# A change to a kernel

A Trainium2 kernel in raw Bass. Each change is traced through the code before it is run; then its result is given, and at the end why.

## The inputs

From the reference program:

~~~python
D_MODEL = 1024
BATCH = 1
SEQ = 256
DEPTH = 2
HEAD_DIM = 64
N_HEADS_A = 4
N_HEADS_B = 6
N_HEADS_C = 6
WIDTH_A = N_HEADS_A * HEAD_DIM
WIDTH_B = N_HEADS_B * HEAD_DIM
WIDTH_C = N_HEADS_C * HEAD_DIM
MIX_WIDTH = WIDTH_A + WIDTH_B + WIDTH_C
DIFF_DIM = HEAD_DIM // 2
ROPE_THETA = 500000.0
ROPE_FRACTION = 4
Q_BLOCK = 128
DILATED_CONFIGS = ((128, 1), (512, 4), (2048, 16))
SW_BLOCK = 64
GRID_W = 64
NA_ROWS_MAX = 8
NA_COLS = 16
D_FF_DENSE = 2816
N_EXPERTS = 8
TOP_K = 2
D_FF_EXPERT = 3584
N_DENSE = (DEPTH + 1) // 2
N_MOE = DEPTH // 2
DEEPNORM_ALPHA = (2 * DEPTH) ** 0.25
DEEPNORM_BETA = (8 * DEPTH) ** -0.25
LN_EPS = 1e-5
NEG = -1e30
kernel_name = 'hybrid_diff_dilated_natten_moe_encoder'
_drawn_inputs = setup_inputs
def setup_inputs(seed: int = 0) -> dict:
    key = jax.random.key(seed)
    ks = jax.random.split(key, 18)
    D = D_MODEL
    f32 = jnp.float32
    def nrm(k, shape, scale):
        return jax.random.normal(k, shape, f32) * scale
    col_scale = np.ones(3 * MIX_WIDTH, np.float32)
    off = 0
    for w in (WIDTH_A, WIDTH_B, WIDTH_C):
        col_scale[off + 2 * w: off + 3 * w] = DEEPNORM_BETA
        off += 3 * w
    return {
        'x': nrm(ks[0], (BATCH, SEQ, D), 1.0),
        'w_in': nrm(ks[1], (DEPTH, D, 3 * MIX_WIDTH), D ** -0.5) * jnp.asarray(col_scale),
        'w_out': nrm(ks[2], (DEPTH, MIX_WIDTH, D), MIX_WIDTH ** -0.5 * DEEPNORM_BETA),
        'beta_mix': 1.0 + nrm(ks[3], (DEPTH, MIX_WIDTH), 0.02),
        'diff_lambda': nrm(ks[4], (DEPTH, 4, DIFF_DIM), 0.1),
        'diff_norm_g': 1.0 + nrm(ks[5], (DEPTH, HEAD_DIM), 0.02),
        'na_rpb': nrm(ks[6], (DEPTH, N_HEADS_C, 2 * NA_ROWS_MAX - 1, 2 * NA_COLS - 1), 0.02),
        'ln1_g': 1.0 + nrm(ks[7], (DEPTH, D), 0.02),
        'ln1_b': nrm(ks[8], (DEPTH, D), 0.02),
        'ln2_g': 1.0 + nrm(ks[9], (DEPTH, D), 0.02),
        'ln2_b': nrm(ks[10], (DEPTH, D), 0.02),
        'ffn_w_gate': nrm(ks[11], (N_DENSE, D, D_FF_DENSE), D ** -0.5),
        'ffn_w_up': nrm(ks[12], (N_DENSE, D, D_FF_DENSE), D ** -0.5),
        'ffn_w_down': nrm(ks[13], (N_DENSE, D_FF_DENSE, D), D_FF_DENSE ** -0.5 * DEEPNORM_BETA),
        'moe_w_router': nrm(ks[14], (N_MOE, D, N_EXPERTS), D ** -0.5),
        'moe_w_gate': nrm(ks[15], (N_MOE, N_EXPERTS, D, D_FF_EXPERT), D ** -0.5),
        'moe_w_up': nrm(ks[16], (N_MOE, N_EXPERTS, D, D_FF_EXPERT), D ** -0.5),
        'moe_w_down': nrm(ks[17], (N_MOE, N_EXPERTS, D_FF_EXPERT, D), D_FF_EXPERT ** -0.5 * DEEPNORM_BETA),
    }
def setup_inputs(seed=0):
    import zlib
    import numpy as np
    out = dict(_drawn_inputs(seed))
    spreads = {}
    factors = {'beta_mix': 7.239, 'diff_lambda': 3.895, 'diff_norm_g': 8.0, 'na_rpb': 64.0}
    for name, (base, spread) in spreads.items():
        noise = np.random.default_rng([zlib.crc32(name.encode()), seed]).standard_normal(out[name].shape)
        drawn = base * np.exp(spread * noise) if base else spread * noise
        out[name] = __import__('jax').numpy.asarray(drawn.astype(out[name].dtype))
    for name, factor in factors.items():
        out[name] = (out[name] * factor).astype(out[name].dtype)
    return out
~~~

## The kernel

This version passes the check below. Parts that the changes do not touch are left out, as marked.

~~~python
from contextlib import ExitStack
import math
import numpy as np
import concourse.bass as bass
from concourse import mybir
P = 128
D = 1024
SEQ = 256
NT = SEQ // P
KT = D // P
DEPTH = 2
HD = 64
HA, HB, HC = 4, 6, 6
WA, WB, WC = HA * HD, HB * HD, HC * HD
# ... lines 15 to 18 left out
F_DENSE, F_EXP, NE = 2816, 3584, 8
# ... lines 20 to 25 left out
CW = 512
# ... lines 27 to 31 left out
AX = mybir.AxisListType
# ... lines 33 to 38 left out
NR = 6
NH = 3
# ... lines 41 to 45 left out
FFN_W = [CW] * (F_DENSE // CW) + [F_DENSE % CW]
# ... lines 47 to 52 left out
MOE_W = [CW] * (F_EXP // CW)
MOE_COL = [2] * len(MOE_W)
U_MOE = 2 * sum(MOE_COL) + F_EXP // 256
NF = F_EXP // P
# ... lines 57 to 61 left out
def interleaved(n_l, n_s):
# ... lines 63 to 66 left out
    order, done, pause = [], 0, False
# ... lines 68 to 82 left out
NCH = len(MOE_W)
TRIO, PAIR, REST = interleaved(2, 3), interleaved(1, 1), interleaved(0, 1)
U_TRIO, U_PAIR, U_REST = len(TRIO), len(PAIR), len(REST)
DUMMY = NE
AT_KEY, AT_LARGE, AT_TRIO, AT_PAIR, AT_REST = 24, 48, 49, 50, 51
# ... lines 88 to 95 left out
def load_order(units):
    large = [u for u, unit in enumerate(units) if unit[0] == "L"]
    free_at = {u: large[o - AHEAD] if o >= AHEAD else o - AHEAD for o, u in enumerate(large)}
    return sorted(range(len(units)), key=lambda u: (free_at.get(u, u), u))
# ... lines 100 to 115 left out
def shape_table():
# ... lines 117 to 138 left out
    for name, rot in (("a", DIFF // 4), ("b", HD // 4)):
        inv = (np.float32(500000.0) ** (-np.arange(0, rot, 2, dtype=np.float32) / np.float32(rot))).astype(np.float32)
        ang = (np.arange(SEQ, dtype=np.float32)[:, None] * inv[None, :]).astype(np.float32)
# ... lines 142 to 147 left out
def encoder(nc, x, w_in, w_out, beta_mix, diff_lambda, diff_norm_g, na_rpb, ln1_g, ln1_b, ln2_g, ln2_b,
            ffn_w_gate, ffn_w_up, ffn_w_down, moe_w_router, moe_w_gate, moe_w_up, moe_w_down, table, out):
    ctx = ExitStack()
    with ctx:
        def sb(name, shape, dt=F32, scope=None):
            return (scope or ctx).enter_context(nc.sbuf_tensor(name, shape, dt))
        def sem(name):
            return ctx.enter_context(nc.semaphore(name))
        raw = sb("raw", [P, NR, UNIT])
# ... lines 157 to 167 stand in the diff
        stats = sb("stats", [P, NT, 12])
        mean_var = sb("mean_var", [P, NT, 2])
        var_eps = sb("var_eps", [P, NT])
        rstd = sb("rstd", [P, NT])
        lam_prod = sb("lam_prod", [P, 2, DIFF])
        lam_sum = sb("lam_sum", [P, 2])
# ... lines 174 to 176 left out
        with ExitStack() as s:
            proj = sb("proj", [P, NT, QKV], scope=s)
            qk_hi = sb("qk_hi", [P, 2 * KT, SEQ], F32R, scope=s)
            qk_lo = sb("qk_lo", [P, 2 * KT, SEQ], F32R, scope=s)
            bias_c = sb("bias_c", [P, HC, 6, GRID_W], scope=s)
            soft = sb("soft", [P, 12 * SEQ], scope=s)
            score = soft[:, 0:4 * SEQ].rearrange("p (a b c) -> p a b c", b=2, c=SEQ)
            prob = soft[:, 4 * SEQ:8 * SEQ].rearrange("p (a b c) -> p a b c", b=2, c=SEQ)
# ... lines 185 to 201 left out
        with ExitStack() as s:
            hT_hi = sb("hT_hi", [P, F_EXP // P, SEQ], F32R, scope=s)
            hT_lo = sb("hT_lo", [P, F_EXP // P, SEQ], F32R, scope=s)
            xs = sb("xs", [P, KT, SMALL], scope=s)
            xg = sb("xg", [P, D // 4], scope=s)
            hs = sb("hs", [P, NF, SMALL], scope=s)
# ... lines 208 to 213 stand in the diff
            comb = sb("comb", [P, NT, NE + 1], scope=s)
            key = sb("key", [P, NT, NE + 1], scope=s)
            work = sb("work", [P, WORK_W], I32, scope=s)
            logit = sb("logit", [P, NT, NE], scope=s)
            rank = sb("rank", [P, NT, NE], scope=s)
            first = sb("first", [P, NT, NE], scope=s)
# ... lines 220 to 222 left out
            gate = sb("gate", [P, 3, NT], scope=s)
# ... lines 224 to 227 left out
            large = sb("large", [P, NE], scope=s)
# ... lines 229 to 234 left out
        bank = ctx.enter_context(nc.psum_tensor("bank", [P, 8, CW], F32))
# ... lines 236 to 242 left out
        ident = const("ident")
# ... lines 244 to 248 left out
        hi_done = sem("hi_done")
        lo_done = sem("lo_done")
        unit_used = sem("unit_used")
# ... lines 252 to 286 left out
        var_ready = sem("var_ready")
        rstd_ready = sem("rstd_ready")
        ln_done = sem("ln_done")
        ln_half = sem("ln_half")
        silu_done = sem("silu_done")
        hid_done = sem("hid_done")
# ... lines 293 to 299 stand in the diff
        logit_psum = sem("logit_psum")
        chosen_ready = sem("chosen_ready")
        diff_ready = sem("diff_ready")
        diff_exped = sem("diff_exped")
        count_psum = sem("count_psum")
# ... lines 305 to 307 left out
        first_hi = sem("first_hi")
# ... lines 309 to 327 left out
        added = sem("added")
        dve_step = sem("dve_step")
        out_done = sem("out_done")
        def small_out(units):
            return 2 if units is REST else 6
        def large_before(units):
            return [sum(1 for unit in units[0:u] if unit[0] == "L") for u in range(len(units))]
        def scatter_units(units, i):
            end = units.index(("S", i, "down", N_DOWN - 1, 0))
            spots = [u for u in range(end + 1, len(units)) if units[u][0] == "L" and units[u][2:4] != ("down", N_DOWN - 2)]
# ... lines 338 to 343 stand in the diff
            return first | {units.index(("S", i, "down", GATHER_AT, 0)): i + 1 for i in range(n_s - 1)}
        def additions(units):
            adds = []
            for u, (who, i, kind, c, part) in enumerate(units):
                if who == "L" and kind == "down" and c >= N_DOWN - 2:
                    adds += [(u, 1, "L", i, 2 * (c - N_DOWN + 2) + h) for h in range(2)]
                if who == "S" and kind == "down" and c == N_DOWN - 1:
                    adds += [(spot + 1, 0, "S", i, q) for spot, quarters in scatter_units(units, i) for q in quarters]
            return [(u, who, i, q) for u, _, who, i, q in sorted(adds, key=lambda a: a[0:2])]
        def added_at(units, who, i, q):
            return [a[1:] for a in additions(units)].index((who, i, q)) + 1
        def ffn_units(w_col):
            return [(c, kind, part, n) for c, n in enumerate(w_col) for kind in ("gate", "up") for part in range(n)]
        SEGMENTS = [("a", 0), ("a", 1), ("b", 0), ("b", 1), ("c", 0), ("c", 1)]
        GROUPS = []
        for seg, (kind, qt) in enumerate(SEGMENTS):
# ... lines 360 to 418 left out
        def _(sp):
            def load_tokens(tt):
                sp.dma_start(xtok[:, tt, :], x[0, tt * P:(tt + 1) * P, :]).then_inc(x_in[tt], 16)
            def load(n, src, free=None, first=True):
                if free is not None:
                    sp.wait_ge(*free)
                elif n >= NR:
                    sp.wait_ge(lo_done, n - NR + 1)
                k = src.shape[1]
                to = raw[:, n % NR, :].rearrange("p (k n) -> p k n", k=k)
                if n in (BASE_IN[0], BASE_MOE) and first:
                    sp.dma_start(to[:, 0:k // 2, :], src[:, 0:k // 2, :]).then_inc(first_in, 16)
                    sp.dma_start(to[:, k // 2:, :], src[:, k // 2:, :]).then_inc(raw_in[n % NR], 16)
                else:
                    sp.dma_start(to, src).then_inc(raw_in[n % NR], 16)
# ... lines 434 to 463 left out
            def expert_loads(units, order, e_large, e_small, off, off_l, again=None):
# ... lines 465 to 475 left out
                for j, u in enumerate(order):
                    who, i, kind, c, part = units[u]
                    if (who, i) not in experts:
                        at = sp.snap(e_large + i if who == "L" else e_small + i)
# ... lines 480 to 511 left out
            sp.wait_ge(unit_used, sp.snap(n_trio * U_TRIO + n_pair * U_PAIR + n_rest * U_REST + (BASE_MOE + LAST_LOAD_USED)))
# ... lines 513 to 587 left out
        def _(act):
# ... lines 589 to 603 left out
            def transposed(rnd, tt):
                for half in range(2):
                    g = 2 * tt + half
                    act.wait_ge(t_psum, 4 * rnd + g + 1)
                    nc.scalar.activation(xT_hi[:, 4 * half:4 * half + 4, tt * P:(tt + 1) * P],
                                         bank[:, FFN_BANKS[g], :].rearrange("p (k t) -> p k t", t=P), ACT.Copy).then_inc(t_hi, 1)
            def qk_group(l, k):
                act.wait_ge(qk_psum, 8 * l + k + 1)
                nc.scalar.activation(qk_part(qk_hi, k), qk_psum_part(k), ACT.Copy).then_inc(qk_hi_in, 1)
            def merged_group(l, m):
                act.wait_ge(m_psum, N_MERGED * l + m + 1)
                nc.scalar.activation(merged_part(qk_hi, m), merged_psum_part(m), ACT.Copy).then_inc(m_hi, 1)
            def proj_copy(l, u, tt):
# ... lines 617 to 619 left out
                else:
                    act.wait_ge(unit_used, BASE_IN[l] + u + 1)
                nc.scalar.activation(proj[:, tt, j * CW:(j + 1) * CW], bank[:, 6 + tt, :],
                                     ACT.Copy).then_inc(proj_in, 1)
            def exps(l, a):
# ... lines 625 to 629 left out
                for i in range(2):
                    at = sum_column(kind, heads, i)
# ... lines 632 to 637 left out
            def prob_copy(l, a):
# ... lines 639 to 643 left out
                nc.scalar.activation(probT[:, ga % 2, 0:n, :], bank[:, 4, 0:n * P].rearrange("p (n q) -> p n q", q=P),
                                     ACT.Copy).then_inc(p_in, 1)
# ... lines 646 to 649 left out
            def hidden_hi(c, w, cb, tts, off_c=0):
                act.wait_ge(h_psum, cb + c + 1 + off_c)
# ... lines 652 to 657 left out
            def gate_up(ub, w, w_col, cb, tts, split, off=0, off_c=0):
                cols = ffn_units(w_col)
                for u, (c, kind, part, parts) in enumerate(cols):
                    n = ub + u
                    if kind == "gate" and part == parts - 1:
                        act.wait_ge(unit_used, n + 1 + off)
                        if cb + c > 0:
                            act.wait_ge(h_psum, cb + c + off_c)
                        for tt in tts:
                            ins = nc.scalar.activation(hid[:, tt, 0:w[c]], bank[:, GATE + tt, 0:w[c]], ACT.Silu)
                        ins.then_inc(silu_done, 1)
# ... lines 669 to 735 left out
            def large_split(at, load, o, off, use):
                n, m = BASE_MOE + load[at[o]], BASE_MOE + o
                if o == 0 and at is LARGE_AT["trio"]:
                    act.wait_ge(unit_used, m - NH + 1)
# ... lines 740 to 744 left out
                if o >= NH:
                    act.wait_ge(unit_used, BASE_MOE + at[o - NH] + 1 + off)
                elif at is LARGE_AT["trio"]:
                    act.wait_ge(unit_used, m - NH + 1)
                else:
                    act.wait_ge(unit_used, BASE_MOE + off)
                nc.scalar.activation(w_hi[:, m % NH, :], raw[:, n % NR, :], ACT.Copy).then_inc(hi_done, 1)
            def gathered_rows(item):
                act.wait_ge(rows_psum, item + 1)
                nc.scalar.activation(xg[:], bank[:, 5, 0:D // 4], ACT.Copy).then_inc(rows_in, 1)
            def gathered(item):
                act.wait_ge(gather_psum, item + 1)
                nc.scalar.activation(xs[:].rearrange("p (g a) j -> p a g j", a=2),
                                     bank[:, 5, D // 4:D // 2].rearrange("p (a g j) -> p a g j", a=2, j=SMALL),
                                     ACT.Copy).then_inc(g_in, 1)
            def small_half(c, kind, cs, used):
                act.wait_ge(unit_used, used)
                if kind == "up":
                    act.wait_ge(s_gate_pair, cs + (c + 1))
                elif c > 1:
                    act.wait_ge(s_up_pair, cs + (c - 1))
                nc.scalar.activation(hid_s[P // 2:P, c % 2, :], bank[P // 2:P, 6 if kind == "gate" else 7, :],
                                     ACT.Copy).then_inc(s_half, 1)
            def small_gate(c, cs):
                act.wait_ge(s_gate, cs + (c + 1))
                nc.scalar.activation(hid_s[0:SMALL, c % 2, :], hid_s[0:SMALL, c % 2, :], ACT.Silu).then_inc(s_silu, 1)
            def small_hidden(c, cs):
                act.wait_ge(s_psum, cs + (c + 1))
# ... lines 773 to 788 stand in the diff
            def run_units(units, at, load, off, use, large, small):
                fix = act.snap if units is not TRIO else int
                for o in range(min(AHEAD, len(at))):
                    large_split(at, load, o, off, use)
                gathers = gathers_behind(units)
                if -1 in gathers:
                    gathered_rows(fix(small + gathers[-1]))
                    gathered(fix(small + gathers[-1]))
                for u, (who, i, kind, c, part) in enumerate(units):
# ... lines 798 to 811 stand in the diff
                        small_outputs(units, off + (n + 1))
                    if u and u - 1 in gathers:
# ... lines 814 to 823 stand in the diff
                        small_hidden(NCH - 1, cs)
                    if u in gathers:
                        gathered_rows(fix(small + gathers[u]))
            use_trio, use_pair, use_rest = (16 * u // NR for u in (U_TRIO, U_PAIR, U_REST))
            with act.If(n_trio > 0):
                with act.Fori(0, n_trio) as r:
                    run_units(TRIO, LARGE_AT["trio"], LOAD_OF["trio"], 0, 0, 0, 0)
# ... lines 831 to 840 left out
        def _(dve):
# ... lines 842 to 846 left out
            def split_lo(n, off=0):
                dve.wait_ge(hi_done, n + 1 + off)
                nc.vector.tensor_tensor(w_lo[:, n % NH, :], raw[:, n % NR, :], w_hi[:, n % NH, :].bitcast(F32),
                                        ALU.subtract).then_inc(lo_done, 1)
            HALVES = (slice(0, UNIT // 2), slice(UNIT // 2, UNIT))
            def first_split_lo(n, times):
# ... lines 853 to 857 left out
                ins.then_inc(lo_done, 1)
# ... lines 859 to 861 left out
            def transposed(rnd, tt):
                for half in range(2):
                    g = 2 * tt + half
                    dve.wait_ge(t_hi, 4 * rnd + g + 1)
                    at = (slice(None), slice(4 * half, 4 * half + 4), slice(tt * P, (tt + 1) * P))
                    nc.vector.tensor_tensor(xT_lo[at], bank[:, FFN_BANKS[g], :].rearrange("p (k t) -> p k t", t=P),
                                            xT_hi[at].bitcast(F32), ALU.subtract).then_inc(t_lo, 1)
            def qk_group(l, k):
                dve.wait_ge(qk_hi_in, 8 * l + k + 1)
                nc.vector.tensor_tensor(qk_part(qk_lo, k), qk_psum_part(k), qk_part(qk_hi, k).bitcast(F32),
                                        ALU.subtract).then_inc(qk_lo_in, 1)
            def merged_group(l, m):
                dve.wait_ge(m_hi, N_MERGED * l + m + 1)
                nc.vector.tensor_tensor(merged_part(qk_lo, m), merged_psum_part(m), merged_part(qk_hi, m).bitcast(F32),
                                        ALU.subtract).then_inc(m_lo, 1)
            def masked_bias(l):
                dve.wait_ge(toeplitz_in, 32 * (l + 1))
                mask = const("mask_c").unsqueeze(1).broadcast_to([P, HC * 6, GRID_W])
                nc.vector.tensor_tensor(bias_c[:].rearrange("p h j c -> p (h j) c"), shifted[:, :, ::-1], mask,
                                        ALU.add).then_inc(bias_ready, 1)
            def rotary(c0, width, half, groups, name, rc, rs, chunk_count):
# ... lines 883 to 890 left out
                nc.vector.tensor_tensor(v[:, :, :, half:2 * half], rc[:, :, :, half:2 * half],
                                        rs[:, :, :, half:2 * half], ALU.add).then_inc(roped, 1)
            def split_router():
                nc.vector.tensor_copy(router_parts[:, :, 0:NE], router[:]).then_inc(wr_split, 1)
                dve.wait_ge(wr_split, 1)
                nc.vector.tensor_tensor(router_parts[:, :, NE:2 * NE], router[:], router_parts[:, :, 0:NE].bitcast(F32),
                                        ALU.subtract).then_inc(wr_split, 1)
            def lambda_terms(l):
                lam_init = 0.8 - 0.6 * math.exp(-0.3 * l)
                link(nc.vector.tensor_tensor(lam_prod[:], lam_in[:, 0:4:2, :], lam_in[:, 1:4:2, :], ALU.mult))
                nc.vector.tensor_reduce(lam_sum[:], lam_prod[:], AX.X, ALU.add).then_inc(lam_summed, 1)
# ... lines 902 to 907 left out
            def row_max(l, a):
# ... lines 909 to 913 left out
                if kind == "a":
                    link(nc.vector.tensor_reduce(nm, s2, AX.X, ALU.max, negate=True))
                    nc.vector.tensor_scalar(nm, nm, DIFF ** -0.5, None, ALU.mult).then_inc(max_done, 1)
# ... lines 917 to 927 left out
                nc.vector.tensor_reduce(nm, sc, AX.X, ALU.max, negate=True).then_inc(max_done, 1)
            def mix_maps(l, a):
# ... lines 930 to 937 left out
                nc.vector.scalar_tensor_tensor(p0, p0, r[:, 0:1], p1, ALU.mult, ALU.add).then_inc(mixed, 1)
            def heads_out(l, seg):
                kind, qt = SEGMENTS[seg]
                c0, w, b0 = {"a": (QA, WA, 0), "b": (QB, WB, WA), "c": (QC, WC, WA + WB)}[kind]
                at = qt * WA if kind == "a" else 0
                return qt, c0, w, b0, bank[:, 5, at:at + w].rearrange("p (h d) -> p h d", d=HD)
            def squares(l, seg):
# ... lines 945 to 950 left out
                nc.vector.tensor_scalar(ms_a[:], ms_a[:], 1.0 / HD, EPS, ALU.mult, ALU.add).then_inc(ms_ready, 1)
            def merge_a(l, seg):
# ... lines 953 to 960 left out
                nc.vector.tensor_tensor(m, oa[:], rms_a[:].unsqueeze(2).broadcast_to([P, HA, HD]),
                                        ALU.mult).then_inc(merged, 1)
            def merge(l, seg):
# ... lines 964 to 969 left out
                nc.vector.tensor_tensor(m, o, r.unsqueeze(2).broadcast_to([P, n, HD]), ALU.mult).then_inc(o_read, 1)
                dve.wait_ge(o_read, l * NSEG + seg + 1)
                mf = proj[:, qt, c0:c0 + w]
                nc.vector.tensor_tensor(mf, mf, row[:, b0:b0 + w], ALU.mult).then_inc(merged, 1)
            def norm_sums(ln, tt, v, banks=None, unit=0, between=None):
                for h in range(2):
                    vh = v[:, h * CW:(h + 1) * CW]
                    if banks:
# ... lines 978 to 980 left out
                        else:
                            dve.wait_ge(unit_used, unit + 1)
# ... lines 983 to 989 left out
                nc.vector.tensor_scalar(var_eps[:, tt:tt + 1], mean_var[:, tt, 1:2], EPS, None,
                                        ALU.add).then_inc(var_ready, 1)
# ... lines 992 to 999 left out
            def normalise_halves(ln, tt, v, gains):
                halves = (slice(0, CW), slice(CW, D))
# ... lines 1002 to 1019 left out
            def hidden_lo(c, w, cb, tts, off_c=0):
                dve.wait_ge(h_hi, cb + c + 1 + off_c)
                for tt in tts:
                    n = w[c] // P
                    b = 4 + tt if len(tts) > 1 else 4 + c % 2
                    at = (slice(None), slice(4 * c, 4 * c + n), slice(tt * P, (tt + 1) * P))
# ... lines 1026 to 1108 left out
            for tt in range(NT):
                for ch in range(2):
                    c = slice(ch * CW, (ch + 1) * CW)
                    nc.vector.tensor_scalar(acc[:, tt, c], xtok[:, tt, c], ALPHA, None,
                                            ALU.mult).then_inc(added, ADDED_0 // 4)
# ... lines 1114 to 1167 left out
            nc.vector.tensor_tensor(top[:, 1, :], top[:, 1, :], top[:, 0, :], ALU.subtract).then_inc(diff_ready, 1)
# ... lines 1169 to 1194 left out
            def large_split(at, load, o, off, off_l):
# ... lines 1196 to 1200 left out
                dve.wait_ge(hi_done, m + 1 + off_l)
                nc.vector.tensor_tensor(w_lo[:, m % NH, :], raw[:, (BASE_MOE + load[at[o]]) % NR, :],
                                        w_hi[:, m % NH, :].bitcast(F32), ALU.subtract).then_inc(lo_done, 1)
# ... lines 1204 to 1206 left out
            def small_gate(c, cs):
# ... lines 1208 to 1211 left out
                nc.vector.tensor_tensor(h[0:P // 2], bank[0:P // 2, 6, :], h[P // 2:P], ALU.add).then_inc(s_gate_pair, 1)
                dve.wait_ge(s_gate_pair, cs + (c + 1))
                nc.vector.tensor_tensor(h[0:SMALL], h[0:SMALL], h[SMALL:2 * SMALL], ALU.add).then_inc(s_gate, 1)
            def small_up(c, cs):
                dve.wait_ge(s_half, cs * 2 + (2 * c + 2))
                h = hid_s[:, c % 2, :]
                nc.vector.tensor_tensor(up_s[0:P // 2], bank[0:P // 2, 7, :], h[P // 2:P], ALU.add).then_inc(s_up_pair, 1)
                dve.wait_ge(s_up_pair, cs + (c + 1))
                nc.vector.tensor_tensor(up_s[0:SMALL], up_s[0:SMALL], up_s[SMALL:2 * SMALL], ALU.add).then_inc(s_up, 1)
# ... lines 1221 to 1240 stand in the diff
                else:
                    dve.wait_ge(unit_used, used)
                add_output(e, q, bank[:, q, :])
            def add_small(k, q, item):
                dve.wait_ge(scatter_psum, item * 4 + (q + 1))
                add_output(k, q, bank[:, SCATTER_BANKS[q], :])
            def run_units(units, at, load, off, off_l, large, small, done):
                fix = dve.snap if units is not TRIO else int
                n_units = len(units)
                adds = [a for a in additions(units) if units is not TRIO or a[0:2] != (n_units - 1, "L")]
                for o in range(min(AHEAD, len(at))):
                    large_split(at, load, o, off, off_l)
                def add_outputs(u):
                    which = {}
                    for k, (v, who, i, q) in enumerate(adds):
                        if v != u:
                            continue
                        if (who, i) not in which:
                            row = dve.snap(n_large + (small + i) + AT_KEY) if who == "S" else fix(large + i)
                            which[who, i] = dve.value_load(work[0:1, bass.ds(row, 1)], min_val=0,
                                                           max_val=DUMMY if who == "S" else NE - 1)
                        same = [a[3] for a in adds[0:k]]
                        dve.wait_ge(added, done + (len(same) - same[::-1].index(q) if q in same else 0))
                        if who == "S":
                            add_small(which[who, i], q, fix(small + i))
                        else:
                            add_large(which[who, i], q, fix(large + i), off + (BASE_MOE + u + 1))
# ... lines 1268 to 1289 stand in the diff
                add_outputs(n_units)
            def last_additions(e):
                made = added_at(TRIO, "L", 1, 1) + ADDED_0
                dve.wait_ge(added, made)
                for q in (2, 3):
# ... lines 1295 to 1297 left out
            with dve.If(n_trio > 0):
                with dve.Fori(0, n_trio) as r:
                    run_units(TRIO, LARGE_AT["trio"], LOAD_OF["trio"], 0, 0, 0, 0, ADDED_0)
# ... lines 1301 to 1306 left out
            with dve.If(more < 1):
                e = dve.value_load(work[0:1, 1:2], min_val=0, max_val=NE - 1)
                dve.wait_ge(added, added_at(TRIO, "L", 1, 1) + ADDED_0)
                final_norm(0)
                last_additions(e)
                dve.wait_ge(added, 20 + ADDED_0)
                final_norm(1)
            steps[0] = steps_ahead
            with dve.If(more > 0):
# ... lines 1316 to 1326 left out
                dve.wait_ge(added, n_trio * 20 + n_pair * 8 + n_rest * 4 + ADDED_0)
# ... lines 1328 to 1330 left out
        def _(pe):
# ... lines 1332 to 1352 left out
            def column_units(n, group, parts, width, xh, xl, tts, b0, off=0, tile_ready=None, next_tile=None,
                             after=0, halves=False):
                for tt in tts:
                    for g, part in enumerate(group):
                        if tile_ready:
                            tile_ready(tt, part)
                        if tt == tts[0] and halves:
                            pe.wait_ge(first_hi, 2)
                        elif tt == tts[0]:
                            pe.wait_ge(hi_done, n + g + 1 + off)
                        slot = (n + g) % NH
                        nk = KT // parts
                        wh = w_hi[:, slot, :].rearrange("p (k n) -> p k n", k=nk)
                        wl = w_lo[:, slot, :].rearrange("p (k n) -> p k n", k=nk)
                        t = slice(tt * P, (tt + 1) * P)
                        o = bank[:, b0 + tt, 0:width]
                        for k in range(nk):
                            kt = part * nk + k
                            if tt == tts[0] and halves and k == nk // 2:
                                pe.wait_ge(hi_done, n + g + 1 + off)
                            with_hi(o, xh[:, kt, t], xl[:, kt, t], wh[:, k, :], kt == 0)
                        if tt == tts[0]:
                            pe.wait_ge(lo_done, n + g + 1 + off)
                        for k in range(nk):
                            kt = part * nk + k
                            ins = nc.tensor.matmul(o, xh[:, kt, t], wl[:, k, :], start=False, stop=kt == KT - 1)
                        if tt == tts[-1]:
                            ins.then_inc(unit_used, 1)
                        if next_tile and g == after and tt != tts[-1]:
                            next_tile(tt + 1)
            def row_units(n, group, last, xh, xl, tts, banks, off=0, tile_ready=None, next_tile=None,
                          after=0):
                for tt in tts:
                    for g, i in enumerate(group):
                        if tile_ready:
                            tile_ready(tt, i * 4 // KT)
                        if tt == tts[0]:
                            pe.wait_ge(hi_done, n + g + 1 + off)
                        slot = (n + g) % NH
                        wh = w_hi[:, slot, :].rearrange("p (k n) -> p k n", k=4)
                        wl = w_lo[:, slot, :].rearrange("p (k n) -> p k n", k=4)
# ... lines 1394 to 1398 left out
                        if tt == tts[0]:
                            pe.wait_ge(lo_done, n + g + 1 + off)
# ... lines 1401 to 1406 left out
                        if tt == tts[-1]:
                            ins.then_inc(unit_used, 1)
                        if next_tile and g == after and tt != tts[-1]:
                            next_tile(tt + 1)
            def feed_forward(ub, w, w_col, cb, xh, xl, tts, off=0, off_c=0, first=None, gathering=None, last_added=None):
                def transposes(c):
                    pe.wait_ge(hid_done, cb + c + 1 + off_c)
                    if cb + c > 0:
                        pe.wait_ge(h_lo, cb + c + off_c)
# ... lines 1416 to 1420 left out
                at = 0
                for c, parts in enumerate(w_col):
                    for kind in ("gate", "up"):
                        if cb + c > 0:
                            pe.wait_ge(silu_done if kind == "gate" else hid_done, cb + c + off_c)
                        if c == 0 and kind == "up" and last_added is not None:
                            pe.wait_ge(added, last_added)
# ... lines 1428 to 1437 left out
                def bank_free(tt, half):
                    if tt == 1:
                        pe.wait_ge(hid_done, cb + len(w) + off_c)
                for group in row_groups(n_rows, tts):
                    i = group[0]
                    if i == 0:
                        pe.wait_ge(silu_done, cb + len(w) + off_c)
                    if i in (0, n_rows - 1 - (n_rows - 1) % 2):
                        pe.wait_ge(h_lo, cb + (len(w) - 1 if i == 0 else len(w)) + off_c)
# ... lines 1447 to 1454 left out
            def column_half(n, part, tt, b, middle=None):
                nk = KT // 2
                slot, t, o = n % NH, slice(tt * P, (tt + 1) * P), bank[:, b + tt, :]
                wh = w_hi[:, slot, :].rearrange("p (k n) -> p k n", k=nk)
                wl = w_lo[:, slot, :].rearrange("p (k n) -> p k n", k=nk)
# ... lines 1460 to 1479 left out
            def out_half(l, i, tt, middle=None):
                n, last = BASE_OUT[l] + i, U_OUT - 1
                slot, t = n % NH, slice(tt * P, (tt + 1) * P)
                wh = w_hi[:, slot, :].rearrange("p (k n) -> p k n", k=4)
                wl = w_lo[:, slot, :].rearrange("p (k n) -> p k n", k=4)
# ... lines 1485 to 1683 left out
            def gather(item):
                pe.wait_ge(rows_in, item + 1)
                for a in range(2):
                    ins = nc.tensor.transpose(bank[:, 5, D // 4 + a * P:D // 4 + (a + 1) * P], xg[:, a * P:(a + 1) * P], ident)
                ins.then_inc(gather_psum, 1)
            def transpose_sel():
# ... lines 1690 to 1702 stand in the diff
                                              hid_s[0:SMALL, c % 2, k * P:(k + 1) * P], ident[0:SMALL, 0:SMALL])
                ins.then_inc(s_psum, 1)
            def small_block(load, use):
                n = BASE_MOE + load
                if load == 0:
                    pe.wait_ge(first_in, 32)
                pe.wait_ge(raw_in[n % NR], 16 * (n // NR + 1) + use)
                return raw[:, n % NR, :].rearrange("p (k n) -> p k n", k=4)
            def small_columns(load, part, b, use):
# ... lines 1712 to 1715 left out
                ins.then_inc(unit_used, 1)
            def small_rows(load, i, b, use):
# ... lines 1718 to 1723 left out
                ins.then_inc(unit_used, 1)
# ... lines 1725 to 1729 left out
            def run_units(units, load, off, off_l, use, large, small, done):
                fix = pe.snap if units is not TRIO else int
# ... lines 1732 to 1736 left out
                def bank5_read():
                    if made["small"]:
                        pe.wait_ge(s_in, fix(small * NCH + made["small"]))
                    if made["sel"]:
                        pe.wait_ge(selT_in, fix(small + made["sel"]))
                    if made["rows"]:
                        pe.wait_ge(rows_in, fix(small + made["rows"]))
                    if made["gather"]:
                        pe.wait_ge(g_in, fix(small + made["gather"]))
                    pe.wait_ge(added, done + made["adds"])
                def rows_behind(u):
                    if u in gathers:
                        bank5_read()
                        gather_rows(fix(small + gathers[u]))
                        made["rows"] += 1
                def gather_behind(u):
                    if u in gathers:
                        bank5_read()
                        gather(fix(small + gathers[u]))
                        made["gather"] += 1
                rows_behind(-1)
                gather_behind(-1)
                if units is TRIO:
                    idle_products(8)
# ... lines 1761 to 1789 stand in the diff
                            pe.wait_ge(g_in, item + 1)
                        elif part == 0:
                            pe.wait_ge(s_gate_pair, cs + c)
                        small_columns(load[u], part, 6, use)
                    elif who == "S" and kind == "up":
# ... lines 1795 to 1800 left out
                    elif who == "S":
                        if c == 0:
                            pe.wait_ge(s_in, cs + (NCH - 1))
                            pe.wait_ge(s_hid, cs + NCH)
                            bank5_read()
                        if c == N_DOWN - 2:
                            pe.wait_ge(s_in, cs + NCH)
                        small_rows(load[u], c, small_out(units), use)
                    if who == "S" and ((kind, part) == ("up", 0) and c > 0 or (kind, c) == ("down", 0)):
                        small_transposes(c - 1 if kind == "up" else NCH - 1)
                        made["small"] += 1
# ... lines 1812 to 1821 stand in the diff
                    for spot, k, quarters in spots:
                        if spot == u:
                            pe.wait_ge(y_in, fix(small + k + 1))
                            bank5_read()
                            for q in quarters:
                                scatter(q)
                            made["adds"] = added_at(units, "S", k, quarters[-1])
            use_trio, use_pair, use_rest = (16 * u // NR for u in (U_TRIO, U_PAIR, U_REST))
            with pe.If(n_trio > 0):
                with pe.Fori(0, n_trio) as r:
                    run_units(TRIO, LOAD_OF["trio"], 0, 0, 0, 0, 0, ADDED_0)
# ... lines 1833 to 1858 left out
~~~

## The check

Each version is built for the chip and then run in the instruction-level simulator with its race detector on. The run must end, and the outputs must be finite and agree with the reference within bounds. A version can fail by a data race, a semaphore race, a deadlock, NaN or inf, wrong values, a read of memory that it has not written, or a refusal by the build. The simulator fills memory that was never written with NaN and refuses most reads of bytes that still belong to an earlier tile. The race detector takes semaphore waits and drains, with what follows from them, as order. Queue order serves between TensorE's matmuls and transposes, except in the row-tile case below; on another engine it does not order a compute instruction's write after an earlier compute instruction's read, whatever the distance. It also counts as data races, when nothing orders them, two engines on one PSUM bank and 32-partition quadrant, reads included; two matmuls from different row tiles of one tiling mode into one bank and quadrant; and two Pool instructions in which different Q7 cores both read or both write the same 16 partitions, the cores being counted from each operand's start partition. A wait on an engine's compute instruction covers its earlier compute instructions. Most reads of SBUF or PSUM bytes last written under another tensor's name are refused, padding included.

## Change 1, to the kernel above

~~~diff
--- before.py
+++ after.py
@@ -157,11 +157,12 @@
         w_hi = sb("w_hi", [P, NH, UNIT], F32R)
         w_lo = sb("w_lo", [P, NH, UNIT], F32R)
         xtok = sb("xtok", [P, NT, D])
-        xT_hi = sb("xT_hi", [P, KT, SEQ], F32R)
-        xT_lo = sb("xT_lo", [P, KT, SEQ], F32R)
+        xT = sb("xT", [P, KT, 2, SEQ], F32R)
+        xT_hi, xT_lo = xT[:, :, 0, :], xT[:, :, 1, :]
         row = sb("row", [P, D])
         acc = sb("acc", [P, NT, D])
         hid = row[:].rearrange("p (t n) -> p t n", t=NT)
+        hidT = row[:].rearrange("p (j s) -> p j s", s=SEQ)
         tab = sb("tab", [P, TABLE_W])
         gain_a = sb("gain_a", [P, DEPTH, HD])
         router_parts = sb("router_parts", [P, KT, 2 * NE], F32R)
@@ -208,6 +209,7 @@
             hid_s = sb("hid_s", [P, 2, CW], scope=s)
             up_s = sb("up_s", [P, CW], scope=s)
             yo = sb("yo", [P, CW], scope=s)
+            upT = sb("upT", [P, 4, SEQ], scope=s)
             sel = sb("sel", [P, NT, P], scope=s)
             selT = sb("selT", [P, NT, P], scope=s)
             chosen = sb("chosen", [P, NT, NE], scope=s)
@@ -293,7 +295,8 @@
         h_psum = sem("h_psum")
         h_hi = sem("h_hi")
         h_lo = sem("h_lo")
-        e_psum = sem("e_psum")
+        tile_done = sem("tile_done")
+        tile_read = sem("tile_read")
         e_hi = sem("e_hi")
         e_lo = sem("e_lo")
         wr_split = sem("wr_split")
@@ -338,6 +341,11 @@
             spots = [min(u, len(units) - 1) for u in (spots + [len(units)] * 2)[0:2]]
             return [(spots[0], (0, 1, 2)), (spots[1], (3,))]
         SCATTER_BANKS = (6, 7, 5, 5)
+        N_TILES = 2 * NF
+        def tile_at(kind, c, j):
+            return (2 * c + (kind == "up")) * 4 + j
+        def tile_bank(kind, c, j):
+            return (tile_at(kind, c, j) + 4) % 5
         def gathers_behind(units):
             first = {-1 if units is REST else 0: 0}
             n_s = 1 + max(i for who, i, *_ in units if who == "S")
@@ -773,16 +781,12 @@
                 nc.scalar.activation(hs[:, 4 * c:4 * c + 4, :],
                                      bank[:, 5, 0:4 * SMALL].rearrange("p (k j) -> p k j", j=SMALL),
                                      ACT.Copy).then_inc(s_in, 1)
-            def large_gate(c, eb):
-                if c > 0:
-                    act.wait_ge(e_psum, eb + 2 * c)
-                for tt in range(NT):
-                    ins = nc.scalar.activation(hid[:, tt, :], bank[:, tt, :], ACT.Silu)
-                ins.then_inc(silu_done, 1)
-            def large_hidden_hi(c, tt, eb):
-                act.wait_ge(e_psum, eb + (2 * c + tt + 1))
-                nc.scalar.activation(hT_hi[:, 4 * c:4 * c + 4, tt * P:(tt + 1) * P],
-                                     bank[:, 4, :].rearrange("p (k t) -> p k t", t=P), ACT.Copy).then_inc(e_hi, 1)
+            def large_gate(c, cb, tiles):
+                act.wait_ge(tile_read, tiles + (tile_at("gate", c, 3) + 1))
+                nc.scalar.activation(hidT, hidT, ACT.Silu).then_inc(silu_done, 1)
+            def large_hidden_hi(c, cb):
+                act.wait_ge(hid_done, cb + (c + 1))
+                nc.scalar.activation(hT_hi[:, 4 * c:4 * c + 4, :], hidT, ACT.Copy).then_inc(e_hi, 1)
             def small_outputs(units, used):
                 act.wait_ge(unit_used, used)
                 nc.scalar.activation(yo[:], bank[:, small_out(units), :], ACT.Copy).then_inc(y_in, 1)
@@ -798,14 +802,13 @@
                     n = BASE_MOE + u
                     before = units[u - 1] if u else None
                     if who == "L":
-                        eb = fix((large + i) * (2 * NCH))
+                        cb, tiles = fix((large + i) * NCH + len(FFN_W)), fix((large + i) * N_TILES)
                     else:
                         cs = fix((small + i) * NCH)
                     if before and (before[0], before[2], before[4]) == ("S", "gate", 1):
                         small_gate(before[3], cs if who == "S" else fix((small + before[1]) * NCH))
                     if (who, kind, part) == ("L", "gate", 1):
-                        act.wait_ge(unit_used, n + 1 + off)
-                        large_gate(c, eb)
+                        large_gate(c, cb, tiles)
                     if who == "S" and kind != "down" and part == 1:
                         small_half(c, kind, cs, off + (n + 1))
                     if (who, kind, c) == ("S", "down", N_DOWN - 1):
@@ -814,10 +817,10 @@
                         gathered(fix(small + gathers[u - 1]))
                     if u in at[0:-AHEAD]:
                         large_split(at, load, at.index(u) + AHEAD, off, use)
-                    if who == "L" and kind == "gate" and c > 0:
-                        large_hidden_hi(c - 1, part, eb)
-                    if who == "L" and kind == "down" and c < 2:
-                        large_hidden_hi(NCH - 1, c, eb)
+                    if (who, kind, part) == ("L", "gate", 0) and c > 0:
+                        large_hidden_hi(c - 1, cb)
+                    if (who, kind, c) == ("L", "down", 0):
+                        large_hidden_hi(NCH - 1, cb)
                     if who == "S" and (kind, part) == ("up", 0) and c > 0:
                         small_hidden(c - 1, cs)
                     if (who, kind, c) == ("S", "down", 0):
@@ -1221,20 +1224,31 @@
                 dve.wait_ge(s_up, cs + (c + 1))
                 dve.wait_ge(s_silu, cs + (c + 1))
                 nc.vector.tensor_tensor(h[0:SMALL], h[0:SMALL], up_s[0:SMALL], ALU.mult).then_inc(s_hid, 1)
-            def large_up(c, cb, used):
-                dve.wait_ge(unit_used, used)
+            def read_tiles(kind, c, to, tiles, ends, used):
+                for j in range(4):
+                    if j < 3:
+                        dve.wait_ge(tile_done, ends + (3 * (2 * c + (kind == "up")) + j + 1))
+                    else:
+                        dve.wait_ge(unit_used, used)
+                    b = tile_bank(kind, c, j)
+                    nc.vector.tensor_reduce(to[:, j, :], bank[:, b, :].rearrange("p (h s) -> p s h", h=2),
+                                            AX.X, ALU.add).then_inc(tile_read, 1)
+            def large_gate(c, eb, tiles, ends, used):
+                dve.wait_ge(e_lo, eb + c)
+                read_tiles("gate", c, hidT, tiles, ends, used)
+            def large_up(c, cb, tiles, ends, used):
+                dve.wait_ge(hid_done, cb + c)
+                read_tiles("up", c, upT, tiles, ends, used)
+                dve.wait_ge(tile_read, tiles + (tile_at("up", c, 3) + 1))
                 dve.wait_ge(silu_done, cb + (c + 1))
-                for tt in range(NT):
-                    ins = nc.vector.tensor_tensor(hid[:, tt, :], hid[:, tt, :], bank[:, NT + tt, :], ALU.mult)
-                ins.then_inc(hid_done, 1)
+                nc.vector.tensor_tensor(hidT, hidT, upT[:], ALU.mult).then_inc(hid_done, 1)
             def add_output(e, q, src):
                 v = acc[:, q // 2, (q % 2) * CW:(q % 2 + 1) * CW]
                 nc.vector.scalar_tensor_tensor(v, src, comb[:, q // 2, bass.ds(e, 1)], v, ALU.mult, ALU.add).then_inc(added, 1)
-            def large_hidden_lo(c, tt, eb):
-                dve.wait_ge(e_hi, eb + (2 * c + tt + 1))
-                at = (slice(None), slice(4 * c, 4 * c + 4), slice(tt * P, (tt + 1) * P))
-                nc.vector.tensor_tensor(hT_lo[at], bank[:, 4, :].rearrange("p (k t) -> p k t", t=P), hT_hi[at].bitcast(F32),
-                                        ALU.subtract).then_inc(e_lo, 1)
+            def large_hidden_lo(c, eb):
+                dve.wait_ge(e_hi, eb + (c + 1))
+                at = slice(4 * c, 4 * c + 4)
+                nc.vector.tensor_tensor(hT_lo[:, at, :], hidT, hT_hi[:, at, :].bitcast(F32), ALU.subtract).then_inc(e_lo, 1)
             def add_large(e, q, item, used):
                 if q < 3:
                     dve.wait_ge(bank_done, item * 3 + (OUT_BANKS + q + 1))
@@ -1268,22 +1282,25 @@
                 for u, (who, i, kind, c, part) in enumerate(units):
                     used = off + (BASE_MOE + u + 1)
                     if who == "L":
-                        cb, eb = fix((large + i) * NCH + len(FFN_W)), fix((large + i) * (2 * NCH))
+                        cb, eb = fix((large + i) * NCH + len(FFN_W)), fix((large + i) * NCH)
+                        tiles, ends = fix((large + i) * N_TILES), fix((large + i) * (6 * NCH))
                     else:
                         cs = fix((small + i) * NCH)
                     add_outputs(u)
+                    if (who, kind, part) == ("L", "gate", 1):
+                        large_gate(c, eb, tiles, ends, used)
                     if (who, kind, part) == ("L", "up", 1):
-                        large_up(c, cb, used)
+                        large_up(c, cb, tiles, ends, used)
                     if (who, kind, part) == ("S", "gate", 1):
                         small_gate(c, cs)
                     if (who, kind, part) == ("S", "up", 1):
                         small_up(c, cs)
                     if u in at[0:-AHEAD]:
                         large_split(at, load, at.index(u) + AHEAD, off, off_l)
-                    if who == "L" and kind == "gate" and c > 0:
-                        large_hidden_lo(c - 1, part, eb)
-                    if who == "L" and kind == "down" and c < 2:
-                        large_hidden_lo(NCH - 1, c, eb)
+                    if (who, kind, part) == ("L", "gate", 0) and c > 0:
+                        large_hidden_lo(c - 1, eb)
+                    if (who, kind, c) == ("L", "down", 0):
+                        large_hidden_lo(NCH - 1, eb)
                     if (who, kind, c, part) == ("S", "up", 0, 1):
                         scatter_matrix(fix(small + i))
                         select(fix(small + (i + 1)))
@@ -1690,13 +1707,33 @@
                 for tt in range(NT):
                     ins = nc.tensor.transpose(bank[:, 5, tt * P:(tt + 1) * P], sel[:, tt, :], ident)
                 ins.then_inc(selT_psum, 1)
-            def large_transposes(c, tt, cb, eb):
-                pe.wait_ge(hid_done, cb + (c + 1))
-                if c or tt:
-                    pe.wait_ge(e_lo, eb + (2 * c + tt))
-                for k in range(4):
-                    ins = nc.tensor.transpose(bank[:, 4, k * P:(k + 1) * P], hid[:, tt, k * P:(k + 1) * P], ident)
-                ins.then_inc(e_psum, 1)
+            def hidden_tiles(m, kind, c, part, tiles, off_l, halves=False):
+                slot = m % NH
+                wh = w_hi[:, slot, :].rearrange("p (k n) -> p k n", k=4)
+                wl = w_lo[:, slot, :].rearrange("p (k n) -> p k n", k=4)
+                if not halves:
+                    pe.wait_ge(hi_done, m + 1 + off_l)
+                for ks in ((0, 1), (2, 3)) if halves else ((0, 1, 2, 3),):
+                    if halves:
+                        pe.wait_ge(*((first_hi, 2) if ks[0] == 0 else (hi_done, m + 1 + off_l)))
+                    for j in range(4):
+                        if part == 0 and ks[0] == 0 and tile_at(kind, c, j) >= 5:
+                            pe.wait_ge(tile_read, tiles + (tile_at(kind, c, j) - 4))
+                        o = bank[:, tile_bank(kind, c, j), :]
+                        for k in ks:
+                            nc.tensor.matmul(o, wh[:, k, j * P:(j + 1) * P],
+                                             xT[:, 4 * part + k, :, :].rearrange("p h s -> p (h s)"),
+                                             start=part == 0 and k == 0, stop=False)
+                pe.wait_ge(lo_done, m + 1 + off_l)
+                for j in range(4):
+                    o = bank[:, tile_bank(kind, c, j), 0:SEQ]
+                    for k in range(4):
+                        ins = nc.tensor.matmul(o, wl[:, k, j * P:(j + 1) * P], xT_hi[:, 4 * part + k, :],
+                                               start=False, stop=part == 1 and k == 3)
+                    if j == 3:
+                        ins.then_inc(unit_used, 1)
+                    elif part == 1:
+                        ins.then_inc(tile_done, 1)
             def small_transposes(c):
                 for k in range(4):
                     ins = nc.tensor.transpose(bank[:, 5, k * SMALL:(k + 1) * SMALL],
@@ -1761,29 +1798,20 @@
                 for u, (who, i, kind, c, part) in enumerate(units):
                     m = BASE_MOE + ahead[u]
                     if who == "L":
-                        cb, eb = fix((large + i) * NCH + len(FFN_W)), fix((large + i) * (2 * NCH))
+                        eb, tiles = fix((large + i) * NCH), fix((large + i) * N_TILES)
                     else:
                         item, cs = fix(small + i), fix((small + i) * NCH)
-                    if who == "L" and kind == "gate":
-                        if part == 0:
-                            pe.wait_ge(silu_done, cb + c)
-                            if c == 0:
-                                pe.wait_ge(added, done + (added_at(units, "L", i - 1, 1) if i else 0))
-                        column_units(m, [part], 2, CW, xT_hi, xT_lo, range(NT), 0, off_l, halves=u == 0 and units is TRIO)
-                    elif who == "L" and kind == "up":
-                        if part == 0:
-                            pe.wait_ge(hid_done, cb + c)
-                            if c == 0 and i:
-                                pe.wait_ge(added, done + added_at(units, "L", i - 1, 3))
-                        column_units(m, [part], 2, CW, xT_hi, xT_lo, range(NT), NT, off_l)
+                    if who == "L" and kind != "down":
+                        if (kind, c, part) == ("gate", 0, 0):
+                            pe.wait_ge(added, done + (added_at(units, "L", i - 1, 3) if i else 0))
+                        hidden_tiles(m, kind, c, part, tiles, off_l, halves=u == 0 and units is TRIO)
                     elif who == "L" and c < N_DOWN - 2:
                         if c == 0:
-                            pe.wait_ge(silu_done, cb + NCH)
-                            pe.wait_ge(hid_done, cb + NCH)
-                            pe.wait_ge(e_lo, eb + 2 * (NCH - 1))
+                            pe.wait_ge(tile_read, tiles + (N_TILES - 1))
+                            pe.wait_ge(e_lo, eb + (NCH - 1))
                         row_units(m, [c], N_DOWN - 1, hT_hi, hT_lo, range(NT), range(2 * NT), off_l)
                     elif who == "L" and c == N_DOWN - 2:
-                        pe.wait_ge(e_lo, eb + 2 * NCH)
+                        pe.wait_ge(e_lo, eb + NCH)
                         row_units(m, [c, c + 1], N_DOWN - 1, hT_hi, hT_lo, range(NT), range(2 * NT), off_l)
                     elif who == "S" and kind == "gate":
                         if part == 0 and c == 0:
@@ -1812,10 +1840,6 @@
                     if (who, kind, c, part) == ("S", "up", 0, 1):
                         transpose_sel()
                         made["sel"] += 1
-                    if who == "L" and kind == "gate" and c > 0:
-                        large_transposes(c - 1, part, cb, eb)
-                    if who == "L" and kind == "down" and c < 2:
-                        large_transposes(NCH - 1, c, cb, eb)
                     rows_behind(u)
                     if u:
                         gather_behind(u - 1)
~~~

### Trace

1. The hunks, in order.
- Buffers: `xT` [P, 8, 2, 256] F32R replaces two tensors, with `xT_hi`/`xT_lo` as views; `hidT` is a second view of `row`; `upT` is new, 4 KiB per partition.
- Semaphores: `e_psum` goes; `tile_done` and `tile_read` arrive.
- Helpers: `N_TILES` = 56; `tile_at` numbers tiles; `tile_bank` = (tile + 4) % 5, banks 0 to 4.
- ACT: SiLU in place on `hidT`; one high copy per chunk into `hT_hi`; `e_hi` now once per chunk.
- DVE: `read_tiles` sums two bank halves; `large_gate` is new; `large_up` goes through `upT`; one low part per chunk, `e_lo` once.
- PE: `hidden_tiles` replaces `large_transposes` and the large gate/up `column_units`; down waits change; gate waits for addition 3 of the previous expert.

2. Space. Attention scope: `proj` 24 KiB (QKV 3072), `qk_hi` plus `qk_lo` 32, `bias_c` 9, `soft` 12, so 77 KiB before its omitted lines. Expert scope: `hT_hi` and `hT_lo` 56, `xs` 1, `xg` 1, `hs` 3.5, `hid_s` 4, `up_s` 2, `yo` 2, `sel` and `selT` 2, so 71.5; with `upT` 75.5 plus small tensors. The scopes are opened one after the other. The full total cannot be formed, since some lines are left out, but the growth stays near or below the larger scope.

3. Operand shapes. The stationary is `wh[:, k, j * P:(j + 1) * P]`, 128 columns; the moving operand is `xT[:, 4 * part + k, :, :]` flattened to 512 contiguous elements. The output is one whole bank, 512 fp32, which is the limit of one matmul. The low product writes 0:256. The reduce reads PSUM as [P, 256, 2] along X and writes fp32 SBUF; one PSUM input on VectorE is legal.

4. Values. Bank columns 0:256 get w_hi·x_hi plus w_lo·x_hi, and 256:512 get w_hi·x_lo. Their sum has the three products of the old split. Row p of tile j is feature 512c + 128j + p. The old transposes put the same feature in `hT[:, 4c + k]`, k = j. The layouts agree.

5. Do the written bits hold across parts? `start=part == 0 and k == 0` clears and writes all 512 columns of that bank. In part 1 every start is False, and the low product adds on written columns. Between the parts only small units run, on banks 5, 6, 7 (`small_out` is 6 when large units exist, scatter uses 6, 7, 5). No other group opens in banks 0 to 4. The last product in columns 256:512 has stop False; the Trainium skill states that `last_mm` has no observable effect on hardware.

6. Bank reuse, first trip. Gate c=0: tiles 0..3 in banks 4, 0, 1, 2. Up c=0: tiles 4..7 in banks 3, 4, 0, 1. Tile 5 waits for `tile_read` ≥ tiles + 1, which is the read of tile 0 in bank 4. Gate c=1: tile 8 in bank 2 waits for 4 reads, tile 3 included; tile 11 in bank 0 waits for 7, tile 6 included. Each wait names exactly the reader of the tile five earlier.

7. Last trip. Up c=6: tiles 52..55 in banks 1, 2, 3, 4; tile 51 in bank 0. Down 0 writes banks 0..3 after `tiles + (N_TILES - 1)` = 55 reads, tiles 0..54. Tile 55 alone may be unread, and bank 4 is not an output bank. The next expert's tile 0 takes bank 4 after PE passed `e_lo` ≥ eb + 7, which follows the last mult and thus tile 55's read.

8. Outputs of the previous expert sit in banks 0..3. The new gate takes 0, 1, 2 and then up takes 3 at once, so a wait for addition 1 would be too little; the code waits for `added_at(units, "L", i - 1, 3)`. Those additions are emitted on DVE at the previous down N_DOWN-2 and N_DOWN-1, before the new gate. Small additions counted ahead of it belong to spots PE has already scattered. No cycle arises.

9. Bank 4 is used earlier than before, in the first MoE unit. Its former users (attention probabilities, dense transposes, perhaps router work) are partly left out. PE enters `If(n_trio > 0)` on a count that the routing produces, after the logits and `xT` parts have been read out. The printed lines show no reader still pending.

10. Counts. `tile_done`: three per tile group at part 1, 14 groups, 42 = 6 * NCH, equal to `ends`. Gate c=0, j=0 waits for 1; up c=6, j=2 waits for 3*13 + 3 = 42. The fourth tile uses `unit_used` with the part 1 value. `e_lo` per expert is 7: gate c=1..6 give six, down 0 the seventh. PE asks for 6 at down 0 (units 0..11 read rows 0..23, chunks 0..5) and 7 at N_DOWN-2 (rows 24..27). All match.

11. Hazards on `hidT`. DVE gate reads for chunk c write it after `e_lo` ≥ eb + c, covering DVE's own low read, which itself waited for ACT's `e_hi`. At c=0 of a later expert eb is a full multiple of 7. SiLU waits for all four reads through `tile_at("gate", c, 3) + 1`; that also covers the removed `unit_used` wait. The mult waits for `silu_done`, the high copy for `hid_done`, the low part for `e_hi`.
For the very first write, earlier DVE reads of `row` must be ordered: `tile_done` comes from PE after it consumed `xT` made from the normed tokens, so the chain reaches them.

12. Hazards on `upT` and `hT`. `upT` is rewritten after `hid_done` ≥ cb + c, past the previous mult; its read waits for `tile_read`, so no same-engine read after write is left open. `hT_hi` of a new expert is written after `hid_done`, which follows a PE instruction later than the old down products.

13. Could the engines lock? At gate part 1, DVE waits for PE's unit o; its split for a later unit comes after. With three slots and splits ahead, PE already has unit o's parts. ACT's SiLU waits for DVE's reads in the same step, then does its split, which DVE awaits only after the reads. At up part 1, DVE needs `silu_done`, given by ACT two steps earlier in the large sequence. At gate 0 of c+1, PE needs reads 4..7, all ahead of any DVE wait on that unit. No cycle.

14. The `halves` path: products k=0, 1 follow `first_hi` ≥ 2, and k=2, 3 follow `hi_done`; `lo_done` precedes the low products. Start is given once per bank, in the first pass.

15. Left open: whether SP reloads `row` after the experts. Its last reader moved from PE's transposes to ACT and DVE at down 0. PE waits for `e_lo` only at N_DOWN-2, so a `unit_used` threshold between those units would not cover it; the lines that would show a reload are left out.

16. Weighing: no printed line gives a fault. The riskiest new access is the five-bank rotation meeting output banks 0..3, closed by `tile_read` ≥ tiles + 55 and by the wait on addition 3. Remaining risk lies in a possible unseen reload of `row` and the unseen earlier users of bank 4. The forecast is that the version passes.

Verdict before the run: it passes the check (chance of passing: 79 in 100).

### Result

The version passed the check.

## Why change 1 passed

A near version was refused by the build:

~~~text
AssertionError: tensor_tensor: in0 and in1 cannot both be in PSUM; an instruction reads at most one non-scalar input from PSUM (copy one to SBUF first)
  line 1317, in _: run_units(TRIO, LARGE_AT["trio"], LOAD_OF["trio"], 0, 0, 0, 0, ADDED_0)
  line 1291, in run_units: large_gate(c, eb, tiles, ends, used)
  line 1238, in large_gate: read_tiles("gate", c, hidT, tiles, ends, used)
  line 1234, in read_tiles: nc.vector.tensor_tensor(to[:, j, :], bank[:, b, 0:SEQ], bank[:, b, SEQ:2 * SEQ],
~~~

From that version to this one:

~~~diff
--- before.py
+++ after.py
@@ -1232,6 +1232,6 @@
                         dve.wait_ge(unit_used, used)
                     b = tile_bank(kind, c, j)
-                    nc.vector.tensor_tensor(to[:, j, :], bank[:, b, 0:SEQ], bank[:, b, SEQ:2 * SEQ],
-                                            ALU.add).then_inc(tile_read, 1)
+                    nc.vector.tensor_reduce(to[:, j, :], bank[:, b, :].rearrange("p (h s) -> p s h", h=2),
+                                            AX.X, ALU.add).then_inc(tile_read, 1)
             def large_gate(c, eb, tiles, ends, used):
                 dve.wait_ge(e_lo, eb + c)
~~~

The easiest place to break is the read of the split banks. `hidden_tiles` leaves two partial sums in one bank: columns 0:256 hold the products with `xT_hi`, and columns 256:512 hold the high weights times `xT_lo`. Here they are added on VectorE.

This version passes a single PSUM operand, `bank[:, b, :].rearrange("p (h s) -> p s h", h=2)`, to `tensor_reduce` over X, which sums the pair for each of 256 columns.

The near version gave `tensor_tensor` both `bank[:, b, 0:SEQ]` and `bank[:, b, SEQ:2 * SEQ]`. The builder stopped with "in0 and in1 cannot both be in PSUM". The rule is in that message. The Trainium skill's page on PSUM agrees and adds that given two, trn2 reads the second as zeros without an error. Such a kernel on a chip was not run, but by that page the `xT_lo` term would be lost.

The rotation holds as well. Tile t waits for `tile_read` at `tiles + (t - 4)`, so tile t-5, the previous user of its bank, has been read. Down 0 takes banks 0 to 3 after `tiles + (N_TILES - 1)`, 55 reads; only tile 55, in bank 4, may be unread. The next expert's gate waits for addition 3, the last read of the old outputs.

The trace in hindsight. The forecast was right. Step 3 decided the point that the near version got wrong: one PSUM input per VectorE instruction. Steps 6, 7, 8 and 10 closed the bank rotation and the counts, and they recount correctly.

Step 15 is false in "PE waits for `e_lo` only at N_DOWN-2". PE also waits at down 0, for `eb + (NCH - 1)`, which is 6; only the full 7 is awaited at N_DOWN-2.

Steps 2, 9, 13 and 15 rested partly on left-out lines. The pass settles that the space fits, and, for the paths that this run took in the simulator, that earlier users of bank 4 are ordered, that the engines do not lock, and that any reload of `row` is ordered. It settles none of the last three for the chip.

To carry over. When a change places two partial sums in one PSUM bank and adds them on VectorE, check that the adding instruction takes only one tensor input from PSUM. Then check that each reuse of a rotating bank waits for the read of the tile that used it before.
